# Attention tail: more heads of the output projection done early, head outputs split through an SBUF copy with GpSimd, new pacing of the fill and tail work

A Trainium2 kernel in Tile, reviewed for correctness before it was run.

## The reference

~~~python
import math, functools
import jax, jax.numpy as jnp
from jax import lax
import numpy as np
D_MODEL = 1024
BATCH = 1
SEQ = 1024
DEPTH = 2
PLE_DIM = 256
N_EVEN = (DEPTH + 1) // 2
N_ODD = DEPTH // 2
A_WIDTH = D_MODEL // 2
A_GROUPS = 4
A_GROUP_DIM = A_WIDTH // A_GROUPS
A_CHUNK = 128
B_HEADS = 4
B_HEAD_DIM = (D_MODEL // 2) // B_HEADS
B_WIDTH = B_HEADS * B_HEAD_DIM
B_CONV = 4
B_CHUNK = 64
C_HEADS = 8
C_HEAD_DIM = D_MODEL // (2 * C_HEADS)
C_VALUE_DIM = 2 * C_HEAD_DIM
Q_BLOCK = 128
D_FF = 4 * D_MODEL
EVEN_IN = 2 * A_WIDTH + 4 * B_WIDTH + 2 * B_HEADS
NORM_EPS = 1e-6
RES_SCALE = 0.5
kernel_name = 'hybrid_gmlp_gdn_diffattn_trunk'
def rms_norm(x, gain):
    xf = x.astype(jnp.float32)
    y = xf * lax.rsqrt(jnp.mean(xf * xf, axis=-1, keepdims=True) + NORM_EPS)
    return (y * gain.astype(jnp.float32)).astype(x.dtype)
def layer_norm(x, gain):
    xf = x.astype(jnp.float32)
    xc = xf - jnp.mean(xf, axis=-1, keepdims=True)
    y = xc * lax.rsqrt(jnp.mean(xc * xc, axis=-1, keepdims=True) + NORM_EPS)
    return (y * gain.astype(jnp.float32)).astype(x.dtype)
def l2_normalize(x):
    xf = x.astype(jnp.float32)
    return xf * lax.rsqrt(jnp.sum(xf * xf, axis=-1, keepdims=True) + NORM_EPS)
def causal_depthwise_conv(x, w):
    k_len, ch = w.shape
    return lax.conv_general_dilated(
        x, w[:, None, :].astype(x.dtype), window_strides=(1,), padding=[(k_len - 1, 0)],
        dimension_numbers=('NWC', 'WIO', 'NWC'), feature_group_count=ch)
def gmlp_spatial_gate(uv, v_gain, w_s, b_s):
    bsz, seq, _ = uv.shape
    u, v = jnp.split(uv, 2, axis=-1)
    v = v.reshape(bsz, seq // A_CHUNK, A_CHUNK, A_GROUPS, A_GROUP_DIM)
    v = layer_norm(v, v_gain.reshape(A_GROUPS, A_GROUP_DIM))
    causal = jnp.tril(jnp.ones((A_CHUNK, A_CHUNK), dtype=bool))
    w = jnp.where(causal, w_s, 0.0)
    s = jnp.einsum('gts,bnsgc->bntgc', w, v) + b_s.T[None, None, :, :, None]
    return u * s.reshape(bsz, seq, A_WIDTH)
def chunk_gated_delta_rule(q, k, v, g, beta):
    bsz, seq, heads, dk = q.shape
    dv = v.shape[-1]
    c = B_CHUNK
    n = seq // c
    f32 = jnp.float32
    def chunks(t):
        t = t.astype(f32).reshape((bsz, n, c, heads) + t.shape[3:])
        return jnp.moveaxis(t, 3, 1)
    q, k, v, g, beta = chunks(q), chunks(k), chunks(v), chunks(g), chunks(beta)
    gc = jnp.cumsum(g, axis=-1)
    causal = jnp.tril(jnp.ones((c, c), dtype=bool))
    strict = jnp.tril(jnp.ones((c, c), dtype=bool), k=-1)
    diff = gc[..., :, None] - gc[..., None, :]
    decay = jnp.where(causal, jnp.exp(jnp.where(causal, diff, 0.0)), 0.0)
    k_beta = k * beta[..., None]
    v_beta = v * beta[..., None]
    a = jnp.where(strict, jnp.einsum('bhnid,bhnjd->bhnij', k_beta, k) * decay, 0.0)
    t_mat = a + jnp.eye(c, dtype=f32)
    solve = functools.partial(lax.linalg.triangular_solve, left_side=True, lower=True,
                              unit_diagonal=True)
    u = solve(t_mat, v_beta)
    w = solve(t_mat, k_beta * jnp.exp(gc)[..., None])
    qk = jnp.einsum('bhnid,bhnjd->bhnij', q, k) * decay
    q_dec = q * jnp.exp(gc)[..., None]
    k_dec = k * jnp.exp(gc[..., -1:] - gc)[..., None]
    g_last = jnp.exp(gc[..., -1])
    xs = tuple(jnp.moveaxis(t, 2, 0) for t in (q_dec, k_dec, u, w, qk, g_last))
    def step(state, inp):
        q_c, k_c, u_c, w_c, qk_c, gl_c = inp
        v_new = u_c - jnp.einsum('bhck,bhkv->bhcv', w_c, state)
        o_c = (jnp.einsum('bhck,bhkv->bhcv', q_c, state)
               + jnp.einsum('bhij,bhjv->bhiv', qk_c, v_new))
        state = state * gl_c[..., None, None] + jnp.einsum('bhck,bhcv->bhkv', k_c, v_new)
        return state, o_c
    state0 = jnp.zeros((bsz, heads, dk, dv), f32)
    _, o = lax.scan(step, state0, xs)
    return jnp.transpose(o, (1, 0, 3, 2, 4)).reshape(bsz, seq, heads, dv)
def gated_deltanet(qkv, z, beta_logit, a_logit, conv_w, a_log, dt_bias, out_gain):
    bsz, seq, _ = qkv.shape
    qkv = jax.nn.silu(causal_depthwise_conv(qkv, conv_w))
    q, k, v = jnp.split(qkv, 3, axis=-1)
    shp = (bsz, seq, B_HEADS, B_HEAD_DIM)
    q = l2_normalize(q.reshape(shp)) * (B_HEAD_DIM ** -0.5)
    k = l2_normalize(k.reshape(shp))
    v = v.reshape(shp)
    beta = jax.nn.sigmoid(beta_logit.astype(jnp.float32))
    g = -jnp.exp(a_log.astype(jnp.float32)) * jax.nn.softplus(
        a_logit.astype(jnp.float32) + dt_bias.astype(jnp.float32))
    o = chunk_gated_delta_rule(q, k, v, g, beta).astype(qkv.dtype)
    o = rms_norm(o, out_gain) * jax.nn.silu(z.reshape(shp))
    return o.reshape(bsz, seq, B_WIDTH)
def alibi_slopes(heads):
    return 2.0 ** (-8.0 * jnp.arange(1, heads + 1, dtype=jnp.float32) / heads)
def diff_attention(qkv, q_gain, k_gain, lam_params, sub_gain, lam_init):
    bsz, seq, _ = qkv.shape
    q, k, v = jnp.split(qkv, 3, axis=-1)
    q = rms_norm(q.reshape(bsz, seq, C_HEADS, 2, C_HEAD_DIM), q_gain) * (C_HEAD_DIM ** -0.5)
    k = rms_norm(k.reshape(bsz, seq, C_HEADS, 2, C_HEAD_DIM), k_gain)
    v = v.reshape(bsz, seq, C_HEADS, C_VALUE_DIM)
    lp = lam_params.astype(jnp.float32)
    lam = jnp.exp(jnp.sum(lp[0] * lp[1])) - jnp.exp(jnp.sum(lp[2] * lp[3])) + lam_init
    slopes = alibi_slopes(C_HEADS)[None, :, None, None, None]
    nblk = seq // Q_BLOCK
    qb = jnp.moveaxis(q.reshape(bsz, nblk, Q_BLOCK, C_HEADS, 2, C_HEAD_DIM), 1, 0)
    kpos = jnp.arange(seq)
    def attend(args):
        q_blk, blk = args
        qpos = blk * Q_BLOCK + jnp.arange(Q_BLOCK)
        dist = (qpos[:, None] - kpos[None, :]).astype(jnp.float32)
        logits = jnp.einsum('bqhrd,bkhrd->bhrqk', q_blk, k).astype(jnp.float32) - slopes * dist
        logits = jnp.where(dist >= 0, logits, -jnp.inf)
        probs = jax.nn.softmax(logits, axis=-1)
        attn = probs[:, :, 0] - lam * probs[:, :, 1]
        return jnp.einsum('bhqk,bkhe->bqhe', attn.astype(v.dtype), v)
    o = lax.map(attend, (qb, jnp.arange(nblk)))
    o = jnp.moveaxis(o, 0, 1).reshape(bsz, seq, C_HEADS, C_VALUE_DIM)
    o = rms_norm(o, sub_gain) * (1.0 - lam_init)
    return o.reshape(bsz, seq, C_HEADS * C_VALUE_DIM)
def setup_inputs(seed: int = 0) -> dict:
    key = jax.random.key(seed)
    ks = jax.random.split(key, 32)
    f32 = jnp.float32
    def normal(k, shape, scale):
        return jax.random.normal(k, shape, f32) * scale
    def gain(k, shape):
        return 1.0 + 0.1 * jax.random.normal(k, shape, f32)
    dt = jnp.exp(jax.random.uniform(ks[9], (N_EVEN, B_HEADS), f32,
                                    minval=math.log(1e-3), maxval=math.log(1e-1)))
    return {
        'x': normal(ks[0], (BATCH, SEQ, D_MODEL), 1.0),
        'p': normal(ks[1], (DEPTH, BATCH, SEQ, PLE_DIM), 1.0),
        'ln_mix_e': gain(ks[2], (N_EVEN, D_MODEL)),
        'w_in_e': normal(ks[3], (N_EVEN, D_MODEL, EVEN_IN), D_MODEL ** -0.5),
        'gmlp_v_gain': gain(ks[4], (N_EVEN, A_WIDTH)),
        'gmlp_ws': normal(ks[5], (N_EVEN, A_GROUPS, A_CHUNK, A_CHUNK), A_CHUNK ** -0.5),
        'gmlp_bs': gain(ks[6], (N_EVEN, A_GROUPS, A_CHUNK)),
        'gdn_conv': normal(ks[7], (N_EVEN, B_CONV, 3 * B_WIDTH), B_CONV ** -0.5),
        'gdn_a_log': jnp.log(jax.random.uniform(ks[8], (N_EVEN, B_HEADS), f32, minval=1.0, maxval=16.0)),
        'gdn_dt_bias': dt + jnp.log(-jnp.expm1(-dt)),
        'gdn_out_gain': gain(ks[10], (N_EVEN, B_HEAD_DIM)),
        'w_out_e': normal(ks[11], (N_EVEN, A_WIDTH + B_WIDTH, D_MODEL), (A_WIDTH + B_WIDTH) ** -0.5 * RES_SCALE),
        'ln_mix_o': gain(ks[12], (N_ODD, D_MODEL)),
        'w_qkv_o': normal(ks[13], (N_ODD, D_MODEL, 3 * C_HEADS * C_VALUE_DIM), D_MODEL ** -0.5),
        'attn_q_gain': gain(ks[14], (N_ODD, C_HEAD_DIM)),
        'attn_k_gain': gain(ks[15], (N_ODD, C_HEAD_DIM)),
        'diff_lambda': normal(ks[16], (N_ODD, 4, C_HEAD_DIM), 0.1),
        'attn_sub_gain': gain(ks[17], (N_ODD, C_VALUE_DIM)),
        'w_out_o': normal(ks[18], (N_ODD, C_HEADS * C_VALUE_DIM, D_MODEL), (C_HEADS * C_VALUE_DIM) ** -0.5 * RES_SCALE),
        'ln_mlp': gain(ks[19], (DEPTH, D_MODEL)),
        'w_mlp1': normal(ks[20], (DEPTH, D_MODEL, D_FF), D_MODEL ** -0.5),
        'w_mlp2': normal(ks[21], (DEPTH, D_FF, D_MODEL), D_FF ** -0.5 * RES_SCALE),
        'ln_ple': gain(ks[22], (DEPTH, D_MODEL)),
        'w_ple_gate': normal(ks[23], (DEPTH, D_MODEL, D_MODEL), D_MODEL ** -0.5),
        'w_ple_proj': normal(ks[24], (DEPTH, PLE_DIM, D_MODEL), PLE_DIM ** -0.5 * RES_SCALE),
    }
def reference(x, p, ln_mix_e, w_in_e, gmlp_v_gain, gmlp_ws, gmlp_bs, gdn_conv, gdn_a_log,
              gdn_dt_bias, gdn_out_gain, w_out_e, ln_mix_o, w_qkv_o, attn_q_gain, attn_k_gain,
              diff_lambda, attn_sub_gain, w_out_o, ln_mlp, w_mlp1, w_mlp2, ln_ple, w_ple_gate,
              w_ple_proj):
    split_at = [2 * A_WIDTH, 2 * A_WIDTH + 3 * B_WIDTH, 2 * A_WIDTH + 4 * B_WIDTH,
                2 * A_WIDTH + 4 * B_WIDTH + B_HEADS]
    h = x
    for layer in range(DEPTH):
        i = layer // 2
        if layer % 2 == 0:
            hn = rms_norm(h, ln_mix_e[i])
            proj = hn @ w_in_e[i]
            a_uv, b_qkv, b_z, b_beta, b_a = jnp.split(proj, split_at, axis=-1)
            a_out = gmlp_spatial_gate(jax.nn.gelu(a_uv), gmlp_v_gain[i], gmlp_ws[i], gmlp_bs[i])
            b_out = gated_deltanet(b_qkv, b_z, b_beta, b_a, gdn_conv[i], gdn_a_log[i],
                                   gdn_dt_bias[i], gdn_out_gain[i])
            h = h + jnp.concatenate([a_out, b_out], axis=-1) @ w_out_e[i]
        else:
            hn = rms_norm(h, ln_mix_o[i])
            lam_init = 0.8 - 0.6 * math.exp(-0.3 * layer)
            o = diff_attention(hn @ w_qkv_o[i], attn_q_gain[i], attn_k_gain[i], diff_lambda[i],
                               attn_sub_gain[i], lam_init)
            h = h + o @ w_out_o[i]
        hn = rms_norm(h, ln_mlp[layer])
        h = h + jnp.square(jax.nn.relu(hn @ w_mlp1[layer])) @ w_mlp2[layer]
        gate = jax.nn.sigmoid(rms_norm(h, ln_ple[layer]) @ w_ple_gate[layer])
        h = h + (p[layer] @ w_ple_proj[layer]) * gate
    return h
_drawn_inputs = setup_inputs
def setup_inputs(seed=0):
    import zlib
    import numpy as np
    out = dict(_drawn_inputs(seed))
    spreads = {}
    factors = {'gmlp_v_gain': 3.496,
     'attn_q_gain': 3.067,
     'attn_k_gain': 3.262,
     'ln_ple': 5.002,
     'diff_lambda': 3.143}
    for name, (base, spread) in spreads.items():
        noise = np.random.default_rng([zlib.crc32(name.encode()), seed]).standard_normal(out[name].shape)
        drawn = base * np.exp(spread * noise) if base else spread * noise
        out[name] = __import__('jax').numpy.asarray(drawn.astype(out[name].dtype))
    for name, factor in factors.items():
        out[name] = (out[name] * factor).astype(out[name].dtype)
    return out
~~~

## The kernel before

This version passed the check below.

Parts that the change does not touch are left out, as marked.

~~~python
import contextlib
import functools
import itertools
import math
from contextlib import ExitStack
import concourse.bass as bass
import concourse.tile as tile
from concourse import mybir
from concourse.masks import make_identity
F32 = mybir.dt.float32
F32R = mybir.dt.float32r
AF = mybir.ActivationFunctionType
ALU = mybir.AluOpType
AX = mybir.AxisListType
PSUM = bass.MemoryType.PSUM
DRAM = bass.MemoryType.DRAM
P = 128
D = 1024
S = 1024
KT = D // P
NT = S // P
HT = 512
EPS = 1e-6
TB = 4
RB = 8
AHEAD = 7
WB = 12
EARLY = 3000
LAG = 3
KA = (6, 5)
MARKS = ((64, 50), (192, 141), (228, 168))
TAIL = 210
FILLA, FILLB, FILLC, FILLD = 62, 36, 28, 29
IDLE = 5
SYSTEMS = "k0 k1,k2 k3 d0,d1 s0,d2 s1 k4,d3 s2 k5,s3 k6 k7 d4,d5 s4,d6 s5,d7 s6,s7,,,,,".split(",")
FILLS = (20, 20, 20, 20, 26, 26, 28, 28)
def f32(ap):
    return ap.bitcast(F32)
class Ordered:
    def __init__(self, tc):
        self.tc, self.engine = tc, tc.nc.tensor
        self.fill = False
        self.start(0)
    def start(self, lag):
        self.lag, self.last, self.before = lag, None, [None] * lag
        self.floor = None
    def slot(self):
        self.before.append(self.last)
    def behind(self, inst, mark):
        self.tc.add_manual_dep(inst.ins, mark, mybir.DependencyInfo(mybir.DependencyClass.NoSync, mybir.DependencyReason.DATA), reason="order of issue")
    def _next(self, inst):
        self.mark = inst.ins.name
        if self.floor:
            self.behind(inst, self.floor)
        if not self.lag:
            return
        if not self.fill:
            self.last = inst.ins
        elif self.before[-self.lag] is not None:
            self.behind(inst, self.before[-self.lag].name)
    def matmul(self, *a, **k):
        self._next(self.engine.matmul(*a, **k))
    def transpose(self, *a, **k):
        self._next(self.engine.transpose(*a, **k))
class Weight:
    def __init__(self, T, srcs, nk, m, lo_engine=None, per=2, raws=None):
        self.T, self.srcs, self.nk, self.m, self.per, self.raws = T, srcs, nk, m, per, raws or []
        self.lo_engine = lo_engine or T.nc.vector
        self.tiles = []
        self.pieces = -(-nk // per)
    def split(self, upto=None):
        while len(self.tiles) < min(upto or self.pieces, self.pieces):
            if len(self.raws) == len(self.tiles):
                self.load()
            self.tiles.append(self.T.parts(self.raws[len(self.tiles)], self.lo_engine))
    def load(self):
        ks = slice(len(self.raws) * self.per, min(self.nk, (len(self.raws) + 1) * self.per))
# ... lines 78 to 86 left out
class Trunk:
    def __init__(self, tc, ctx):
        self.tc, self.nc = tc, tc.nc
        nc = self.nc
        self.cp = ctx.enter_context(tc.tile_pool(name="const", bufs=1))
        self.wp = ctx.enter_context(tc.tile_pool(name="w", bufs=2))
        self.hp = ctx.enter_context(tc.tile_pool(name="hs", bufs=1))
        self.tp = ctx.enter_context(tc.tile_pool(name="tmp", bufs=TB))
        self.sp = ctx.enter_context(tc.tile_pool(name="small", bufs=2))
        self.rp = ctx.enter_context(tc.tile_pool(name="region", bufs=1))
        self.ps = ctx.enter_context(tc.tile_pool(name="ps", bufs=2, space=PSUM))
        self.wide = ("mm",)
        self.dp = ctx.enter_context(tc.tile_pool(name="dram", bufs=1, space=DRAM))
        self.n = self.turn = 0
        self.pe = Ordered(tc)
        self.ident = self.cp.tile([P, P], F32, name="ident")
        make_identity(nc, self.ident)
        self.ones = self.cp.tile([P, 1], F32, name="ones")
        nc.vector.memset(self.ones, 1.0)
        self.mhalf = self.cp.tile([P, 16], F32, name="mhalf")
        nc.vector.memset(self.mhalf, -0.5)
        warm = self.cp.tile([P, 1], F32, name="warm")
# ... lines 109 to 113 left out
    def tmp(self, cols=HT):
        t = self.tp.tile([P, HT], F32, tag="t", name=self.nm("t"))
        return t if cols == HT else t[:, :cols]
    def slot(self, tag, shape, dt=F32, name="s"):
        return self.rp.tile(shape, dt, tag=tag, name=self.nm(name))
    def aux(self, shape, tag, name):
        return self.ps.tile(shape, F32, tag=tag, name=self.nm(name))
# ... lines 121 to 125 left out
    def raw(self, n, m):
        return self.wp.tile([P, n, m], F32, tag="raw", name=self.nm("raw"), bufs=RB)
    def parts(self, raw, lo_engine):
        hi, lo = (self.wp.tile(list(raw.shape), F32R, tag="w", name=self.nm("w"), bufs=WB) for _ in range(2))
# ... lines 130 to 136 left out
    def stream(self, projs, first=None):
        def load(j):
            if j < len(projs):
                return Weight(self, projs[j].srcs, KT, projs[j].m, projs[j].lo_engine)
        nxt, later = first or load(0), []
        nxt.split()
        for j, cur in enumerate(projs):
            w, nxt = nxt, load(j + 1)
            while first and j == 0 and len(nxt.raws) < nxt.pieces:
                nxt.load()
            for u, after in enumerate(cur.units(w)):
# ... lines 148 to 165 left out
    def hs_parts(self, half, k):
        return [self.hp.tile([P, HT], F32R, tag=f"{u}{half}{k}", name=self.nm(u)) for u in ("hi", "lo")]
    def split(self, src, hi, lo, lo_engine=None):
        self.nc.scalar.copy(hi, src)
        self.split_mark = (lo_engine or self.nc.vector).tensor_tensor(lo, src, f32(hi), ALU.subtract).ins.name
        return hi, lo
    def put_h(self, k, half, h, gain):
        nc = self.nc
        hi, lo = self.hs_parts(half, k)
        nc.scalar.activation(hi, h, AF.Copy, scale=gain)
        nc.vector.scalar_tensor_tensor(lo, h, gain, f32(hi), ALU.mult, ALU.subtract)
        self.hs_new[half][k] = (hi, lo)
    def add_square(self, half, h):
        nc = self.nc
        if self.sqs[half] is None:
            self.sqs[half] = self.sp.tile([P, HT], F32, tag=f"sqs{half}", name=self.nm("sqs"), bufs=1)
# ... lines 182 to 189 left out
    def rms(self, half, sqs, ms=None, rows=True, far=False):
        nc = self.nc
        if ms is None:
# ... lines 193 to 195 left out
            ms = self.sp.tile([P, 4], F32, tag="ms", name=self.nm("ms"))
            nc.vector.tensor_scalar(ms, pt[:, 0:4], 1.0 / D, EPS, ALU.mult, ALU.add)
        r = self.sp.tile([P, 4], F32, tag=f"r{half}", name=self.nm("r"))
        nc.gpsimd.tensor_tensor(r, ms, self.mhalf[:, 0:4], ALU.pow)
        rb = None
        if rows and far:
            d = self.dp.tile([4, P], F32, name=self.nm("rd"))
            nc.sync.dma_start(d.rearrange("t p -> p t"), r)
            rb = self.sp.tile([P, HT], F32, tag=f"rb{half}", name=self.nm("rb"), bufs=1)
            nc.sync.dma_start(rb, d.rearrange("t p -> (t p)").partition_broadcast(P))
        elif rows:
# ... lines 207 to 209 left out
            rb = self.sp.tile([P, HT], F32, tag=f"rb{half}", name=self.nm("rb"), bufs=1)
            nc.scalar.copy(rb, pb)
        return r, rb
    def mlp(self, x, x_tags, gain, w1, w2, gain_next, h_dram, p, last):
        nc = self.nc
        NCH = 8
# ... lines 216 to 223 left out
        def operands():
            t3 = []
            for k in range(4):
                for m in (k, 4 + k):
                    self.normed(x[1][m], m, 1, gain)
                tt(x12[k], x22[k], x12[k], ALU.subtract)
                t3.append(self.split(x12[k], *self.hs_parts(1, k)))
            t2 = large(("A4", "A5"))
# ... lines 232 to 235 left out
            def make_t4():
                for k in range(4):
                    tt(x21[k], x21[k], x11[k], ALU.subtract)
                t4 = [self.split(x21[k], *t) for k, t in enumerate(large((x_tags[1][0], x_tags[0][0])))]
                t1s.extend(tt(self.tmp(), x22[k], x11[k], ALU.subtract) for k in range(4))
                return t4
            def make_t1():
# ... lines 243 to 245 left out
        gd = [[self.dp.tile([2, P, HT], F32, name=self.nm("gd")) for _ in range(NCH)] for _ in range(7)]
# ... lines 247 to 256 left out
        def product(raws, b, ps=None):
            a = [self.parts(raw, nc.vector) for raw in raws]
            new = not ps
            ps = ps or [self.mm_ps() for _ in range(2)]
            for i in range(2):
                for k in range(4):
                    self.mm3(ps[i], [y[:, k % 2, i * P : (i + 1) * P] for y in a[k // 2]], b[k], new and k == 0, k == 3, not new)
                marks.append(self.pe.mark)
            return ps
# ... lines 266 to 273 left out
        def places(c):
            o = 2 * (c % 2)
            us[c], g11s[c] = tiles((f"c{o}", f"c{o + 1}"), "u"), tiles((f"c{4 + o}", f"c{5 + o}"), "g")
            return us[c], g11s[c]
        def front(c, away=None):
            u, g11 = (tiles(("c8", "c9"), "u"), tiles(("c10", "c11"), "g")) if away else places(c)
            ps = product(block(c, 0, 0), b11)
            for i in range(2):
                nc.scalar.copy(u[i], ps[i])
            product(block(c, 0, 1), b21, ps)
            for i in range(2):
                relu2(g11[i], ps[i])
            for i, t in enumerate((*u, *g11) if away else ()):
                nc.sync.dma_start(away[i], t)
        def sums(c):
            s1 = self.slot("B", [P, 2, 2, 256], F32, "s1")
# ... lines 290 to 301 left out
        def work():
            g12, g21, g22 = (tiles((f"c{8 + 2 * i}", f"c{9 + 2 * i}"), "g") for i in range(3))
            v, g2 = ([self.sp.tile([P, HT], F32, tag=f"{n}{h}", name=self.nm("v"), bufs=1) for n in ("sqs", "rb")] for h in range(2))
# ... lines 305 to 383 left out
        away = {c: self.dp.tile([4, P, HT], F32, name=self.nm("away")) for c in (2, 3, 4)}
# ... lines 385 to 410 left out
        NK = 16
        keep = {}
        def kept(half, k):
            return self.hp.tile([P, 1, HT], F32, tag=f"{('hi', 'lo')[k % 2]}{half}{k // 2}", name=self.nm("keep"))
# ... lines 415 to 557 left out
    def ple_out(self, pT, acc, gain, wg, wpj, out):
        nc = self.nc
        o = out.rearrange("(t p) f -> p t f", p=P)
        rh = self.sp.tile([P, NT], F32, tag="rh", name=self.nm("rh"))
        nc.vector.tensor_scalar(rh[:, 0:4], self.r[0], 0.5, None, ALU.mult)
        a11, a12, a22 = self.hs[0][0:4], self.hs[0][4:], self.hs[1][4:]
        R = range(4)
# ... lines 565 to 574 left out
        def right(n, make):
            b = []
            for k in R:
# ... lines 578 to 580 left out
                else:
                    hi, lo = (self.wp.tile([P, 1, HT], F32R, tag="w", name=self.nm("w"), bufs=WB)[:, 0] for _ in range(2))
# ... lines 583 to 633 left out
        u = [self.sp.tile([P, HT], F32, tag=f"rb{h}", name=self.nm("u"), bufs=1) for h in range(2)]
        u.append(self.sp.tile([P, HT], F32, tag="sqs0", name=self.nm("u"), bufs=1))
# ... lines 636 to 639 left out
        u.append(self.sp.tile([P, HT], F32, tag="sqs1", name=self.nm("u"), bufs=1))
# ... lines 641 to 653 left out
        s1, s2 = ([self.hp.tile([P, HT], F32, tag=f"{n}1{k}", name=self.nm("s")) for k in R] for n in ("hi", "lo"))
# ... lines 655 to 679 left out
        v = [self.hp.tile([P, HT], F32, tag=f"hi1{k}", name=self.nm("v")) for k in R]
# ... lines 681 to 706 left out
    def load_x(self, rows, half, gain, h_dram):
        nc = self.nc
        ss = self.sp.tile([P, 2, 4], F32, tag="ssx", name=self.nm("ssx"))
        junk = self.slot("B", [P, 2, HT], F32, "junk")
        def keep(k, ps):
            xt = self.slot(f"c{k % 4}", [P, HT], F32, "xt")
            (nc.vector.tensor_copy if k % 4 else nc.scalar.copy)(xt, ps)
            nc.sync.dma_start(h_dram[k, :, half * HT : (half + 1) * HT], xt)
        def squares(i, u):
# ... lines 716 to 734 left out
        with contextlib.nullcontext() if half else self.tc.high_priority(EARLY):
            for i in range(0 if half else 4):
                squares(i // 2, i % 2)
            ms = self.sp.tile([P, 4], F32, tag="ms", name=self.nm("ms"))
# ... lines 739 to 744 left out
    def attn_consts(self, q_gain, k_gain, lam, sub_gain, lam_init):
        nc, cp = self.nc, self.cp
        qg = cp.tile([P, 1], F32, name="qg")
        kg = cp.tile([P, 1], F32, name="kg")
# ... lines 749 to 752 left out
        sg = cp.tile([P, 1], F32, name="sg")
        nc.sync.dma_start(sg, sub_gain.rearrange("(p o) -> p o", o=1))
        nc.vector.tensor_scalar(sg, sg, 1.0 - lam_init, None, ALU.mult)
        lp = self.tmp(256)
        nc.sync.dma_start(lp, lam.rearrange("a b -> (a b)").partition_broadcast(P))
# ... lines 758 to 760 left out
        e = cp.tile([P, 2], F32, name="lame")
# ... lines 762 to 764 left out
        nl = cp.tile([P, 1], F32, name="nlam")
        nc.vector.tensor_tensor(nl, e[:, 1:2], e[:, 0:1], ALU.subtract)
        nc.vector.tensor_scalar(nl, nl, -lam_init, None, ALU.add)
        self.qg, self.kg, self.sg, self.nlam = qg, kg, sg, nl
    def attention(self, w_qkv, w_out, gain_next, h_dram):
        nc = self.nc
        NB = NT
        hs, r = list(self.hs), list(self.r)
        self.mixed = [[None] * KT, [None] * KT]
        al = self.slot("B", [P, S], F32, "al")
        inst = nc.gpsimd.iota(al, pattern=[[1, S]], base=-(S - P), channel_multiplier=-1, allow_small_or_imprecise_dtypes=True)
        self.pe.behind(inst, self.mlp_mark)
        nc.gpsimd.affine_select(al, al, pattern=[[-1, S]], base=S - P, channel_multiplier=1, compare_op=ALU.is_ge, fill=-1.0e30)
        e2 = self.sp.tile([P, NT], F32, tag="rh", name="e2")
        for h in range(2):
# ... lines 780 to 782 left out
        o_dram = self.dp.tile([7, 2, 2, P, HT], F32, name="o_dram")
        def tok(t):
            return t // 4, slice((t % 4) * P, (t % 4 + 1) * P)
        def proj(label, srcs, t2s, evac):
            def units(w):
                for t2 in t2s:
                    ps = self.mm_ps()
                    for i in range(2):
                        h, c = tok(2 * t2 + i)
                        for k in range(KT):
                            self.mm3(ps[:, 256 * i : 256 * (i + 1)], [x[:, c] for x in hs[h][k]], w.at(k), k == 0, k == KT - 1)
                            if k == 3 or (k == 7 and i == 0):
                                yield None
                    yield evac(t2, ps)
            n = 256 // len(srcs)
            return Proj(label, [(ap, i * n) for i, ap in enumerate(srcs)], 256, units, 4 * len(t2s), nc.gpsimd)
        def proj_qk(hd, qk):
            def evac(t2, ps):
# ... lines 801 to 805 left out
                ss = self.sp.tile([P, 2, 4], F32, tag="ss", name=self.nm("ss"))
                nc.vector.tensor_reduce(ss, sq.rearrange("p (t g d) -> p t g d", t=2, g=4), AX.X, ALU.add)
                nc.vector.scalar_tensor_tensor(ss, ss, 1.0 / 64, e2[:, 2 * t2 : 2 * t2 + 2].unsqueeze(2).to_broadcast([P, 2, 4]), ALU.mult, ALU.add)
                f = self.sp.tile([P, 8], F32, tag="ssf", name=self.nm("ssf"))
                nc.gpsimd.tensor_tensor(f, ss.rearrange("p t g -> p (t g)"), self.mhalf[:, 0:8], ALU.pow)
                def scale():
                    for i in range(2):
                        nc.vector.tensor_tensor(
                            qk[i][t2 // 2][:, 2 * (t2 % 2) : 2 * (t2 % 2) + 2, :].rearrange("p t (g d) -> p t g d", d=64),
                            ps.rearrange("p (t i g d) -> p t i g d", t=2, i=2, d=64)[:, :, i],
                            f.rearrange("p (t i g) -> p t i g", t=2, i=2)[:, :, i].unsqueeze(3).to_broadcast([P, 2, 2, 64]), ALU.mult)
                return scale
            return proj(f"qk{hd}", [w_qkv[:, i * D + hd * P : i * D + (hd + 1) * P] for i in range(2)], range(4), evac)
        def proj_v(pr, hf, out):
            def evac(t2, ps):
                if len(out) == pr:
                    out.append(self.slot(f"A{pr % 2}", [P, NT, 256], F32, "v"))
                for i in range(2):
                    t = 2 * t2 + i
                    nc.scalar.activation(out[pr][:, t, :], ps[:, 256 * i : 256 * (i + 1)], AF.Copy, scale=r[t // 4][:, t % 4 : t % 4 + 1])
            return proj(f"v{pr}", [w_qkv[:, 2 * D + pr * 256 : 2 * D + (pr + 1) * 256]], (2 * hf, 2 * hf + 1), evac)
        half = (slice(0, 64), slice(64, P))
# ... lines 828 to 836 left out
        def begin(hd):
            qk = qks[hd]
            ks = self.slot(f"A{2 + hd % 2}", [P, 2, S], F32R, "ks")
            def put_k(hf):
# ... lines 841 to 843 left out
                for r in range(2):
                    own, other = half[r], half[1 - r]
                    dst = ks[:, r, hf * HT : (hf + 1) * HT]
                    nc.scalar.activation(dst[own], pt[own], AF.Copy, scale=self.kg[own])
                    nc.vector.scalar_tensor_tensor(dst[other], pt[own], self.kg[own], f32(dst[own]), ALU.mult, ALU.subtract)
            def put_q(b2):
                pt = self.aux([P, HT], "tr", "tr")
# ... lines 851 to 854 left out
                for r in range(2):
                    own, other = half[r], half[1 - r]
                    nc.scalar.activation(qh[own, r], pt[own, 0 : 2 * P], AF.Copy, scale=self.qg[own])
                    nc.vector.tensor_copy(qh[other, r], f32(qh[own, r]))
                    nc.vector.scalar_tensor_tensor(ql[own, r], pt[own, 0 : 2 * P], self.qg[own], f32(qh[own, r]), ALU.mult, ALU.subtract)
                return qh, ql
            put_k(0)
            heads[hd] = [ks, put_k, put_q, put_q(0)]
        class Block:
            def __init__(me, hd, b):
# ... lines 865 to 867 left out
                if b == 0:
                    heads[hd] += [
                        self.sp.tile([P, NB, 2], F32, tag="sums", name=self.nm("sums")),
                        self.sp.tile([P, NB], F32, tag="osq", name=self.nm("osq"))]
                me.sums, me.osq = heads[hd][4:6]
                me.nm = self.sp.tile([P, 2, 2], F32, tag="nm", name=self.nm("nm"))
            def logits(me, r):
# ... lines 875 to 884 left out
                for c in range(nch):
# ... lines 886 to 889 left out
                    nc.vector.tensor_tensor_reduce(
                        out=lg[:, k0:k1], in0=ps[:, : k1 - k0], in1=al[:, u0 + k0 : u0 + k1], scale=-1.0,
                        scalar=3.0e38 if c == 0 else nm[:, r, 0:1], op0=ALU.add, op1=ALU.min, accum_out=nm[:, r, c : c + 1])
                nc.scalar.activation(lg[:, :n], lg[:, :n], AF.Exp, bias=nm[:, r, nch - 1 : nch], scale=-1.0, accum_out=me.sums[:, b, r : r + 1])
            def combine(me):
                b, n, sums = me.b, me.n, me.sums
                rs = self.sp.tile([P, 1], F32, tag="rs", name=self.nm("rs"))
# ... lines 897 to 899 left out
            def transpose(me):
                me.aT = []
                for c in range((me.n + HT - 1) // HT):
# ... lines 903 to 906 left out
                    me.aT.append(self.slot(next(aT_tag), [P, HT], F32, "aT"))
                    nc.scalar.copy(me.aT[c][:, : (k1 - k0) * P], pt[:, : (k1 - k0) * P])
            def value(me):
                hd, b = me.hd, me.b
                if b % 4 == 0:
                    os[hd].append(self.slot(f"c{6 + b // 4}", [P, 4, P], F32, "o"))
                o, v = os[hd], vs[hd // 2]
                po = self.aux([P, P], "sc", "po")
                for k in range(b + 1):
                    self.pe.matmul(po, lhsT=me.aT[k // 4][:, (k % 4) * P : (k % 4 + 1) * P], rhs=v[:, k, (hd % 2) * P : (hd % 2 + 1) * P], start=k == 0, stop=k == b)
                nc.vector.tensor_copy(o[b // 4][:, b % 4, :], po)
                sq = self.tmp(P)
                nc.scalar.activation(sq, po, AF.Square, accum_out=me.osq[:, b : b + 1])
                if b % 4 < 3:
                    return
                hf, osq = b // 4, me.osq
                bs = slice(4 * hf, 4 * hf + 4)
                c0 = self.sp.tile([P, 4], F32, tag="c0", name=self.nm("c0"))
                nc.vector.reciprocal(c0, me.sums[:, bs, 0])
                nc.vector.tensor_tensor(osq[:, bs], osq[:, bs], c0, ALU.mult)
                nc.vector.tensor_tensor(osq[:, bs], osq[:, bs], c0, ALU.mult)
                nc.vector.tensor_scalar(osq[:, bs], osq[:, bs], 1.0 / P, EPS, ALU.mult, ALU.add)
                f = self.sp.tile([P, 4], F32, tag="of", name=self.nm("of"))
                nc.gpsimd.tensor_tensor(f, osq[:, bs], self.mhalf[:, 0:4], ALU.pow)
                nc.gpsimd.tensor_tensor(f, f, c0, ALU.mult)
                nc.gpsimd.tensor_tensor(o[hf], o[hf], f.unsqueeze(2).to_broadcast([P, 4, P]), ALU.mult)
                if hd < 7:
                    waiting.append((me.g, hd, hf))
        def put_o(hd, hf, o):
            away = hd < 7
            pt = self.aux([P, HT], "tr", "tr")
            for t in range(4):
                self.pe.transpose(pt[:, t * P : (t + 1) * P], o[:, t, :], self.ident)
            if away:
                hi = self.slot(f"c{6 + hf}", [P, HT], F32R, "ohi")
                lo = self.tp.tile([P, HT], F32R, tag="t", name=self.nm("olo"))
            else:
                hi, lo = parts(hf, hd)
            nc.scalar.activation(hi, pt, AF.Copy, scale=self.sg)
            nc.vector.scalar_tensor_tensor(lo, pt, self.sg, f32(hi), ALU.mult, ALU.subtract)
            if away:
                nc.sync.dma_start(o_dram[hd, hf, 0], f32(hi))
                nc.sync.dma_start(o_dram[hd, hf, 1], f32(lo))
        def parts(hf, i):
            self.mixed[hf][i] = [self.hp.tile([P, HT], F32R, tag=f"{n}{hf}{i}", name=self.nm("o" + n)) for n in ("hi", "lo")]
            return self.mixed[hf][i]
        def fetch_o(hf, i):
            for j, t in enumerate(parts(hf, i)):
                nc.sync.dma_start(f32(t), o_dram[i, hf, j])
        waiting = []
        qks, vs, os = [[] for _ in range(8)], [], [[] for _ in range(8)]
        projs = [proj_v(0, 0, vs), proj_qk(0, qks[0]), proj_v(0, 1, vs)]
        for hd in range(1, 8):
            projs.append(proj_qk(hd, qks[hd]))
            if hd < 7:
                projs.append(proj_v((hd + 1) // 2, (hd + 1) % 2, vs))
        fill = self.stream(projs)
        for _ in range(24):
            next(fill)
        begin(0)
        marks = [(0, 0), *MARKS]
        state = [0, 0]
        def pump():
            i = state[0] = state[0] + 1
            for (i0, u0), (i1, u1) in zip(marks, marks[1:]):
                if i0 < i <= i1:
                    want = u0 + (u1 - u0) * (i - i0) / (i1 - i0)
                    while state[1] < want:
                        next(fill)
                        state[1] += 1
            if i > TAIL and (state[1] < 168 or i % 4):
                next(tail, None)
        def tails():
            for hf in range(2):
                while state[1] < 160 + 8 * hf:
                    yield
                for i in range(KA[hf]):
                    fetch_o(hf, i)
            for hf in range(2):
                yield from self.mix_part(hf, KA[hf], w_out, h_dram)
        tail = tails()
        blocks = []
        for g in range(8 * NB + 2):
            if g < 8 * NB:
                hd, b = divmod(g, NB)
                blocks.append(Block(hd, b))
                blocks[g].logits(0)
            if 0 < g <= 8 * NB:
                blocks[g - 1].combine()
            pump()
            if g < 8 * NB and b % 2 and b < NB - 1:
                q = heads[hd][2]((b + 1) // 2)
            if g > 1:
                blocks[g - 2].transpose()
            pump()
            if g < 8 * NB:
                if b == 3 - (hd < 7):
                    heads[hd][1](1)
                blocks[g].logits(1)
            pump()
            if g > 1:
                blocks[g - 2].value()
            pump()
            if waiting and waiting[0][0] < g - 2:
                _, i, hf = waiting.pop(0)
                put_o(i, hf, os[i][hf])
            if g < 8 * NB:
                if b % 2 and b < NB - 1:
                    heads[hd][3] = q
                if b == 6 + (hd == 6) and hd < 7:
                    begin(hd + 1)
        for _ in tail:
            pass
        for i, hf in ((5, 1), (6, 0), (6, 1)):
            fetch_o(hf, i)
        put_o(7, 0, os[7][0])
        put_o(7, 1, os[7][1])
    def mix_part(self, h, n, w_out, h_dram):
        nc = self.nc
        cols = slice(h * HT, (h + 1) * HT)
        for m in range(KT):
            if m % 2 == 0:
                w = self.weight(w_out[0 : n * P, m * P : (m + 2) * P], n, 256)
            res = self.tmp()
            nc.sync.dma_start(res, h_dram[m, :, cols])
            ps = self.mm_ps()
            for k in range(n):
                self.mm3(ps, w.at(k, slice((m % 2) * P, (m % 2 + 1) * P)), self.mixed[h][k], k == 0, k == n - 1)
                if k % 2:
                    yield
            nc.vector.tensor_tensor(res, res, ps, ALU.add)
            nc.sync.dma_start(h_dram[m, :, cols], res)
    def mix_out(self, h, acc, w_out, h_dram, gain_next, k0=0, late=0):
        nc = self.nc
        cols = slice(h * HT, (h + 1) * HT)
        n = KT - k0
        wide = 256 if n == KT else 512
        pss, place = {}, {}
        order = [(m, i) for m in range(KT) for i in range(n)]
        if late:
            order[: 2 * n] = sorted(order[: 2 * n], key=lambda o: (o[1] >= n - late, o))
        for m, i in order:
            ml = m % (wide // P)
            if i == 0:
                if ml == 0:
                    w = self.weight(w_out[k0 * P :, m * P : m * P + wide], n, wide, per=512 // wide)
                a = place[m] = acc(m)
                nc.sync.dma_start(a, h_dram[m, :, cols])
                pss[m] = self.mm_ps()
            a, ps = place[m], pss[m]
            k = (i + late) % n
            if h == 1 and k0 and (m, i) == (5, 0):
                self.pe.floor = self.rb_mark
            self.mm3(ps, w.at(k, slice(ml * P, (ml + 1) * P)), self.mixed[h][k0 + k], i == 0, i == n - 1)
# ... lines 1061 to 1069 left out
        if h == 0:
# ... lines 1071 to 1073 left out
            for m in range(KT):
# ... lines 1075 to 1078 left out
                hi, lo = self.hs_new[0][m] = self.hs_parts(0, m)
                nc.scalar.copy(hi, a)
                lows.append(nc.vector.tensor_tensor(lo, a, f32(hi), ALU.subtract).ins.name)
        yield
    def normed(self, a, m, h, gain):
        self.nc.vector.scalar_tensor_tensor(a, a, gain[:, m : m + 1], self.rb[h], ALU.mult, ALU.mult)
        return a
    def even_mix(self, first, rows_of_rest, rest_of_x, w_in, ws, bs, conv, a_log, dt_bias, v_gain, o_gain, masks, w_out, gain_next, h_dram):
        nc = self.nc
        NC = NT
        G = 4
        HD = 128
        mk = self.cp.tile([P, 192], F32, name="mk")
# ... lines 1092 to 1104 left out
        U, V = carve([P, P], 0), carve([P, P], 0)
# ... lines 1106 to 1117 left out
        z_dram = self.dp.tile([NC, P, 512], F32, name="z_dram")
# ... lines 1119 to 1133 left out
        tails = carve([P, 12, 3])
        state = self.slot("c7", [P, G, HD], F32, "state")
        nc.vector.memset(state, 0.0)
        hi_sums = self.cp.tile([P, NC * G], F32R, name="hi_sums")
        def gates():
            nc.scalar.activation(nea, nea, AF.Exp)
            nc.scalar.activation(hb, ba[:, :, 0:4], AF.Tanh, scale=0.5)
            nc.vector.tensor_scalar(beta, hb, 0.5, 0.5, ALU.mult, ALU.add)
            nc.vector.tensor_scalar(hb, beta, 0.5, None, ALU.mult)
# ... lines 1143 to 1153 left out
            nc.scalar.activation(eg.rearrange("p a c h -> p a (c h)"), pg, AF.Exp)
            parts = self.tmp(P).rearrange("p (k q x) -> p k q x", k=2, q=2)
            hi = hi_sums
            nc.scalar.copy(hi, pg[:, 0])
            for k in range(2):
                nc.scalar.copy(parts[:, k, 0], f32(hi))
                nc.vector.tensor_tensor(parts[:, k, 1], pg[:, 0], f32(hi), ALU.subtract)
            pt = aux([P, P], "aux", "pgt")
            self.pe.transpose(pt, parts.rearrange("p k q x -> p (k q x)"), self.ident)
            nc.scalar.copy(own[64:P], pt[64:P])
            other = self.tmp(P)
            nc.vector.memset(other[64:P], 1.0)
# ... lines 1166 to 1176 left out
        def proj_qkv(i, j, hfs):
            def units(w):
                for hf in hfs:
# ... lines 1180 to 1187 left out
                    for ml in range(2):
# ... lines 1189 to 1202 left out
                        y = self.tmp()
                        nc.scalar.activation(y, cx[:, 3:], AF.Copy, scale=conv[:, 3, m : m + 1])
                        for tap in range(3):
                            nc.vector.scalar_tensor_tensor(y, cx[:, tap : tap + HT], conv[:, tap, m : m + 1], y, ALU.mult, ALU.add)
                        th = self.tmp()
                        nc.scalar.activation(th, y, AF.Tanh, scale=0.5)
                        nc.vector.scalar_tensor_tensor(qkv[i, hf][:, m % 4], th, 1.0, y, ALU.add, ALU.mult)
                        made.add((i, hf, m % 4))
# ... lines 1211 to 1213 left out
        def proj_tok(label, w, t2, done):
            wide = w.m > 256
            ps = [] if wide else [self.mm_ps()]
            for i in range(2):
# ... lines 1218 to 1222 left out
                for k in range(KT):
                    self.mm3(o, [x[:, c] for x in hs[t // 4][k]], w.at(k), k == 0, k == KT - 1)
                    if k % 2 and (k < 7 or i == 0):
                        yield None
            yield done(ps if wide else [ps[0][:, 0:256], ps[0][:, 256:512]])
        def proj_z(j):
            def units(w):
                for t2 in range(4):
                    def done(ps):
                        z = self.tmp() if j else self.slot(f"c{2 + t2 % 2}", [P, HT], F32, "z")
                        for i in range(2):
                            if j == 0:
                                nc.vector.tensor_scalar(ba[:, 2 * t2 + i], ps[i][:, 256:264], rt(2 * t2 + i), None, ALU.mult)
                            nc.scalar.activation(z[:, i * 256 : (i + 1) * 256], ps[i][:, 0:256], AF.Copy, scale=rt(2 * t2 + i))
                        th = self.tmp() if j else self.slot(f"c{4 + t2 % 2}", [P, HT], F32, "z")
                        nc.scalar.activation(th, z, AF.Tanh, scale=0.5)
                        nc.vector.scalar_tensor_tensor(z, th, 1.0, z, ALU.add, ALU.mult)
                        nc.gpsimd.tensor_tensor(z.rearrange("p (a d) -> p a d", d=HD), z.rearrange("p (a d) -> p a d", d=HD), bc(og, 4, 1), ALU.mult)
                        nc.sync.dma_start(z_dram[2 * t2 : 2 * t2 + 2, :, j * 256 : (j + 1) * 256].rearrange("t p f -> p t f"), z.rearrange("p (t f) -> p t f", t=2))
                    yield from proj_tok("z", w, t2, done)
# ... lines 1243 to 1245 left out
        uv_dram = self.dp.tile([2, NT, P, 512], F32, name="uv_dram")
        def beside(main, side, every, start=0):
            for n, x in enumerate(main):
                if n >= start and n % every == 0:
                    next(side, None)
                yield x
        def proj_uv(col, j):
            def units(w):
                for t2 in range(4):
                    def done(ps):
                        if (col, j) == (0, 1) and t2 < 2:
                            for i in range(2):
                                nc.scalar.activation(guv[0, 0][:, 2 * t2 + i, 256:512], ps[i], AF.Gelu_apprx_tanh, scale=rt(2 * t2 + i))
                            return
                        t = self.tmp()
                        for i in range(2):
                            nc.scalar.activation(t[:, 256 * i : 256 * (i + 1)], ps[i], AF.Gelu_apprx_tanh, scale=rt(2 * t2 + i))
                        nc.sync.dma_start(uv_dram[col, 2 * t2 : 2 * t2 + 2, :, j * 256 : (j + 1) * 256].rearrange("t p f -> p t f"), t.rearrange("p (t f) -> p t f", t=2))
                    yield from proj_tok("uv", w, t2, done)
# ... lines 1265 to 1272 left out
        def norm_v(hf):
# ... lines 1274 to 1277 left out
            for t2 in range(2):
                ts = slice(2 * t2, 2 * t2 + 2)
                nc.sync.dma_start(gv[:, ts], uv_dram[1, 4 * hf + 2 * t2 : 4 * hf + 2 * t2 + 2].rearrange("t p f -> p t f"))
                mean = self.sp.tile([P, 2, G], F32, tag="lmean", name=self.nm("mean"))
                var = self.sp.tile([P, 2, G], F32, tag="lvar", name=self.nm("var"))
# ... lines 1283 to 1290 left out
                rv = self.sp.tile([P, 2, G], F32, tag="lrv", name=self.nm("rv"))
# ... lines 1292 to 1330 left out
        def put_ab(hf, k, pt):
            hi = self.hp.tile([P, HT], F32R, tag=f"hi{hf}{k}", name=self.nm("ahi"))
            lo = self.hp.tile([P, HT], F32R, tag=f"lo{hf}{k}", name=self.nm("alo"))
# ... lines 1334 to 1344 left out
        spill = self.dp.tile([NC, 2, P, G * P], F32, name="spill")
        diag = self.dp.tile([2, 2, 2, NC // 2, G, 32, 32], F32, name="diag")
        am_dram = self.dp.tile([2, NC // 2 * G, P, P], F32, name="am_dram")
        xt_dram = self.dp.tile([2, NC // 2 * G, P, P], F32, name="xt_dram")
# ... lines 1349 to 1357 left out
        def inverse_length(l2, name, n=1):
            nc.vector.tensor_scalar(l2, l2, 4 * EPS, None, ALU.add)
            rn = self.sp.tile([P, n * G], F32, tag=name, name=self.nm(name), bufs=3)
# ... lines 1361 to 1368 left out
        def scale(hf):
            cs = slice(4 * hf, 4 * hf + 4)
            rk = inverse_length(flat(lengths[hf]), "rk", 4).rearrange("p (c h) -> p c h", h=G)
            sc = scales[hf] = self.sp.tile([P, 4, G], F32, tag="sc", name=self.nm("sc"), bufs=2)
# ... lines 1373 to 1376 left out
        def keys(c):
# ... lines 1378 to 1381 left out
            if c % 4 == 0:
                lengths[c // 4] = self.sp.tile([P, 4, G], F32, tag="l2k", name=self.nm("l2"), bufs=2)
# ... lines 1384 to 1510 left out
        def prep(c):
# ... lines 1512 to 1530 left out
            l2 = self.sp.tile([P, G], F32, tag="l2", name=self.nm("l2"))
# ... lines 1532 to 1574 left out
        def emit_out(c, o, vn, rq):
            sq = vn
            nc.scalar.activation(sq, o, AF.Square)
            so = self.sp.tile([P, G], F32, tag="so", name=self.nm("so"))
# ... lines 1579 to 1582 left out
            fo = self.sp.tile([P, G], F32, tag="fo", name=self.nm("fo"))
# ... lines 1584 to 1650 left out
        SLOTS = ("s", "p", "s", "p", "s", "p")
        def chunk(st, front, n, parts=SLOTS):
            gens = dict(s=st, p=front)
            for what, units in zip(parts, share(n, len(parts))):
# ... lines 1655 to 1695 left out
def trunk(tc, x, p, ln_mix_e, w_in_e, gmlp_v_gain, gmlp_ws, gmlp_bs, gdn_conv, gdn_a_log, gdn_dt_bias, gdn_out_gain,
          w_out_e, ln_mix_o, w_qkv_o, attn_q_gain, attn_k_gain, diff_lambda, attn_sub_gain, w_out_o, ln_mlp, w_mlp1,
          w_mlp2, ln_ple, w_ple_gate, w_ple_proj, masks, out):
    with ExitStack() as ctx:
        T = Trunk(tc, ctx)
        nc = tc.nc
        h_dram = T.dp.tile([KT, P, S], F32, name="h_dram")
# ... lines 1703 to 1714 left out
        cols = T.cp.tile([P, P], F32, name="cols")
# ... lines 1716 to 1771 left out
_INS = ['x', 'p', 'ln_mix_e', 'w_in_e', 'gmlp_v_gain', 'gmlp_ws', 'gmlp_bs', 'gdn_conv', 'gdn_a_log', 'gdn_dt_bias',
        'gdn_out_gain', 'w_out_e', 'ln_mix_o', 'w_qkv_o', 'attn_q_gain', 'attn_k_gain', 'diff_lambda', 'attn_sub_gain',
        'w_out_o', 'ln_mlp', 'w_mlp1', 'w_mlp2', 'ln_ple', 'w_ple_gate', 'w_ple_proj']
_OUTS = [((1, 1024, 1024), 'float32')]
# ... lines 1776 to 1783 left out
def kernel(**inputs):
# ... lines 1785 to 1791 left out
    for name in _INS + ['masks']:
        a = _np.ascontiguousarray(inputs[name]) if name != 'masks' else _masks()
        arrays[f"in_{name}_dram"] = a
        args.append(nc.dram_tensor(f"in_{name}_dram", a.shape, _mybir.dt.from_np(a.dtype), kind="ExternalInput").ap())
    for i, (shape, dtype) in enumerate(_OUTS):
        dt = _mybir.dt.from_np(_np.dtype(dtype))
        args.append(nc.dram_tensor(f"out_{i}_dram", shape, dt, kind="ExternalOutput").ap())
# ... lines 1799 to 1803 left out
~~~

## The change

The change moves more of the attention output projection into the attention loop, so that seven heads of the first token half and six of the second are accumulated by `mix_part` before the last head ends. The projection fill is paced to finish slightly earlier, and tail steps are taken four times in five once it has finished. For heads written to `o_dram`, the scaled output goes to an SBUF tile `u` first. ScalarE then makes the high part and GpSimd the low part, which relieves VectorE, and `put_o` for second halves is moved one trip later.

~~~diff
--- before.py
+++ after.py
@@ -26,10 +26,10 @@
 AHEAD = 7
 WB = 12
 EARLY = 3000
 LAG = 3
-KA = (6, 5)
-MARKS = ((64, 50), (192, 141), (228, 168))
+KA = (7,6)
+MARKS = ((64, 50), (192, 142), (226, 168))
 TAIL = 210
 FILLA, FILLB, FILLC, FILLD = 62, 36, 28, 29
 IDLE = 5
 SYSTEMS = "k0 k1,k2 k3 d0,d1 s0,d2 s1 k4,d3 s2 k5,s3 k6 k7 d4,d5 s4,d6 s5,d7 s6,s7,,,,,".split(",")
@@ -937,17 +937,19 @@
             pt = self.aux([P, HT], "tr", "tr")
             for t in range(4):
                 self.pe.transpose(pt[:, t * P : (t + 1) * P], o[:, t, :], self.ident)
             if away:
-                hi = self.slot(f"c{6 + hf}", [P, HT], F32R, "ohi")
-                lo = self.tp.tile([P, HT], F32R, tag="t", name=self.nm("olo"))
-            else:
-                hi, lo = parts(hf, hd)
+                u = self.slot(f"c{6 + hf}", [P, HT], F32, "ou")
+                hi, lo = [self.tp.tile([P, HT], F32R, tag="t", name=self.nm("o" + n)) for n in ("hi", "lo")]
+                nc.scalar.activation(u, pt, AF.Copy, scale=self.sg)
+                nc.scalar.copy(hi, u)
+                nc.gpsimd.tensor_tensor(lo, u, f32(hi), ALU.subtract)
+                nc.sync.dma_start(o_dram[hd, hf, 0], f32(hi))
+                nc.sync.dma_start(o_dram[hd, hf, 1], f32(lo))
+                return
+            hi, lo = parts(hf, hd)
             nc.scalar.activation(hi, pt, AF.Copy, scale=self.sg)
             nc.vector.scalar_tensor_tensor(lo, pt, self.sg, f32(hi), ALU.mult, ALU.subtract)
-            if away:
-                nc.sync.dma_start(o_dram[hd, hf, 0], f32(hi))
-                nc.sync.dma_start(o_dram[hd, hf, 1], f32(lo))
         def parts(hf, i):
             self.mixed[hf][i] = [self.hp.tile([P, HT], F32R, tag=f"{n}{hf}{i}", name=self.nm("o" + n)) for n in ("hi", "lo")]
             return self.mixed[hf][i]
         def fetch_o(hf, i):
@@ -973,9 +975,9 @@
                     want = u0 + (u1 - u0) * (i - i0) / (i1 - i0)
                     while state[1] < want:
                         next(fill)
                         state[1] += 1
-            if i > TAIL and (state[1] < 168 or i % 4):
+            if i > TAIL and (state[1] < 168 or i % 5):
                 next(tail, None)
         def tails():
             for hf in range(2):
                 while state[1] < 160 + 8 * hf:
@@ -1006,9 +1008,9 @@
             pump()
             if g > 1:
                 blocks[g - 2].value()
             pump()
-            if waiting and waiting[0][0] < g - 2:
+            if waiting and waiting[0][0] <= g - (4 if g % 8 < 5 else 3):
                 _, i, hf = waiting.pop(0)
                 put_o(i, hf, os[i][hf])
             if g < 8 * NB:
                 if b % 2 and b < NB - 1:
@@ -1016,10 +1018,11 @@
                 if b == 6 + (hd == 6) and hd < 7:
                     begin(hd + 1)
         for _ in tail:
             pass
-        for i, hf in ((5, 1), (6, 0), (6, 1)):
-            fetch_o(hf, i)
+        for hf in range(2):
+            for i in range(KA[hf], 7):
+                fetch_o(hf, i)
         put_o(7, 0, os[7][0])
         put_o(7, 1, os[7][1])
     def mix_part(self, h, n, w_out, h_dram):
         nc = self.nc
~~~

## The check

The check is the build for the chip, then a run in the instruction-level simulator with its race detector on. The run must end, and the outputs must be finite and agree with the reference within bounds. The ways it can end:

A. it passes
B. a data race: two accesses to the same memory (SBUF, PSUM or DRAM) that nothing orders, a PSUM bank conflict among them
C. a semaphore race: a wait that different increments can meet, or an increment or clear that is not ordered with a wait and can change what the wait sees
D. deadlock or hang: instructions wait on each other for ever, whether the build finds the cycle, the simulator stops, or the run times out
E. NaN or inf turns up in an output or on the way
F. wrong values: finite, but they differ from the reference by more than the check allows
G. a read of memory that was never written or still holds another tile's data, or an access out of bounds
H. the build refuses the kernel: no space, an operand or instruction that the hardware rules do not allow, or a check of the builder such as low-precision accumulation
I. the chip stops the program with an error

## The review, before the run

**Order of `o_dram` writes and fetches (most doubtful).** `put_o(hd, hf, ...)` writes `o_dram[hd, hf, j]`. `fetch_o(hf, i)` reads `o_dram[i, hf, j]` inside `tails()` as soon as `state[1]` reaches `160 + 8 * hf`. Tile derives dependencies from the order in which the code issues accesses, so each fetch must be issued after its put. Nothing in `tails()` tests that. Only pacing numbers, such as those in `MARKS`, `KA`, `TAIL` and the `waiting` rule, arrange it.

Each trip `g` has four pumps, `i = 4g+1 .. 4g+4`.

First half, new numbers:
- Between 192 and 226, `want = 142 + 26*(i-192)/34`.
- At i=214 it is 158.8, so `state[1]` is 159. At i=215 it is 159.6, so `state[1]` becomes 160.
- 215 is above `TAIL` and `state[1] < 168`, so `next(tail)` runs and issues `fetch_o(0, 0..6)`.
- i=215 is the third pump of trip 53, which comes before `blocks[g - 2].value()`.

Producer of `(6, 0)`:
- It needs block 6*8+3 = 51, whose `value()` runs in trip 53 after that third pump. Only there is `(51, 6, 0)` appended to `waiting`.
- At g=53, `53 % 8 = 5`, and 51 <= 50 is false. At g=54, 51 <= 51 is true.
- `put_o(6, 0)` is therefore issued at the end of trip 54, after the fetch.

So `fetch_o(0, 6)` reads two 128x512 planes of `o_dram` that nothing has written. The later put only gains a write-after-read edge. The final loop cannot repair it, because `range(KA[0], 7)` is `range(7, 7)`, which is empty. `mix_part(0, 7, ...)` then multiplies by `mixed[0][6]`, loaded from that memory.

The old version was safe. `KA[0] = 6` needed only `put_o(5, 0)`, issued at trip 46, while the fetch came at i=217, trip 54. Head 6 was fetched after the loop.

**Second half.** `want` passes 167 at i=225, the first pump of trip 56, and `fetch_o(1, 0..5)` follows. Block 47 gives `put_o(5, 1)` at trip 51 under the new rule (47 <= 51-4). This is safe. `(6, 1)` is put at trip 59 and fetched after the tail, also safe.

**Slots c6/c7.** `o` is read by four transposes before `u` takes the same tag. For hf=0, `u` comes at trip 8hd+6 and the next `o` at 8hd+10. For hf=1, `u` comes at 8hd+11 and the next `o` at 8hd+14. No tile is read after its successor's first write.

**Ring `t`, four slots.** `hi` and `lo` now take two slots, beside one `res` and short-lived squares. Each is released after its DMA, and no cycle is visible.

**`hi0k`/`lo0k` reuse.** The fill has 192 units, 24 of them run first. At `state[1] == 160` only the two second-half `t2` of `qk7` remain, so half 0 of `hs` is no longer read. At 168 all projections are issued.

**Engines and numerics.** GpSimd cannot read PSUM (the Trainium skill, "PSUM — Partial Sum Buffer"). The new code obeys this by giving it `u` and `hi`, both in SBUF. The hi/lo split of the rounded `u` is sound.

**Odd weights.** `n = 7` gives four pieces, eight of the `WB = 12` slots. A piece of one k-tile already occurred with `n = 5`. `mix_out` should now see n=1 and n=2, and `(i + late) % n` stays valid. Its omitted lines are less certain.

**How it shows.** The read is ordered, so the race detector has nothing to report. The bytes were never written, and the simulator holds NaN there. The first wrong event is the unwritten read. If that is not flagged itself, NaN surfaces in the matmuls or the output.

The place that deserves the least trust is `for i in range(KA[hf]): fetch_o(hf, i)` at hf=0, i=6.

A 4%, B 2%, C 1%, D 4%, E 34%, F 3%, G 50%, H 2%, I 0%

Forecast: G

## The result

The version produced NaN or inf.

~~~text
NonfiniteError: o_dram_12232 has 65536 nan elements, 100%
~~~

## The repair

A later version passed the same check. Against the failing version:

~~~diff
--- before.py
+++ after.py
@@ -21,20 +21,20 @@
 NT = S // P
 HT = 512
 EPS = 1e-6
 TB = 4
 RB = 8
 AHEAD = 7
 WB = 12
 EARLY = 3000
 LAG = 3
-KA = (7,6)
-MARKS = ((64, 50), (192, 142), (226, 168))
+KA = (6,5)
+MARKS = ((64, 50), (192, 139), (232, 168))
 TAIL = 210
 FILLA, FILLB, FILLC, FILLD = 62, 36, 28, 29
 IDLE = 5
 SYSTEMS = "k0 k1,k2 k3 d0,d1 s0,d2 s1 k4,d3 s2 k5,s3 k6 k7 d4,d5 s4,d6 s5,d7 s6,s7,,,,,".split(",")
 FILLS = (20, 20, 20, 20, 26, 26, 28, 28)
 def f32(ap):
     return ap.bitcast(F32)
 class Ordered:
     def __init__(self, tc):
@@ -970,19 +970,19 @@
         state = [0, 0]
         def pump():
             i = state[0] = state[0] + 1
             for (i0, u0), (i1, u1) in zip(marks, marks[1:]):
                 if i0 < i <= i1:
                     want = u0 + (u1 - u0) * (i - i0) / (i1 - i0)
                     while state[1] < want:
                         next(fill)
                         state[1] += 1
-            if i > TAIL and (state[1] < 168 or i % 5):
+            if i > TAIL and (state[1] < 168 or i % 4):
                 next(tail, None)
         def tails():
             for hf in range(2):
                 while state[1] < 160 + 8 * hf:
                     yield
                 for i in range(KA[hf]):
                     fetch_o(hf, i)
             for hf in range(2):
                 yield from self.mix_part(hf, KA[hf], w_out, h_dram)
~~~

## Which parts matter

Each of these was run through the same check:

- only the part of the repair at lines 30 to 31 (from `KA = (7,6)`) of the failing version: passed the check
- only the part of the repair at lines 979 to 979 (from `if i > TAIL and (state[1] < 168 or i % 5):`) of the failing version: produced NaN or inf, as before

## Why

The fault is a fetch issued before the put that fills its source. The line that makes it so is `KA = (7,6)`, through `for i in range(KA[hf]): fetch_o(hf, i)` in `tails()`. `tails()` waits only on the projection count, `while state[1] < 160 + 8 * hf`. It never asks whether `put_o` has been issued for the heads it fetches.

The count in the failing version uses pumps `i = 4g+1 .. 4g+4` in trip g:

- Between i=192 and i=226, `want = 142 + 26*(i-192)/34`. It is 158.8 at i=214 and 159.6 at i=215, so `state[1]` reaches 160 at i=215, the third pump of trip 53.
- 215 is above `TAIL` and `state[1]` is below 168, so `next(tail, None)` runs in that pump and issues `fetch_o(0, 0)` to `fetch_o(0, 6)`.
- Head 6, half 0 ends with block 51. Its `value()` runs in trip 53, after that third pump, and only then appends to `waiting`. The new rule needs 51 <= 50 in trip 53 and 51 <= 51 in trip 54, so `put_o(6, 0)` comes at the end of trip 54.

Dependencies follow the order of the code, so the early fetch gets no edge from the later put. The put is held behind the fetch instead. The fetch reads `o_dram[6, 0, j]` unwritten, and the simulator fills such memory with NaN. One such plane is 128 × 512 = 65536 elements, which matches "o_dram_12232 has 65536 nan elements, 100%". The report names `o_dram`, the tensor that the fetch reads, so the NaN appears to be caught at the fetch, before `mix_part` multiplies that data.

Of the repair, the hunk with `KA = (6,5)` and the new `MARKS` passed by itself. The hunk that turns `i % 5` back into `i % 4` still gave NaN by itself. That second line has nothing to do with the fault: while `state[1] < 168` it calls the tail in every pump past `TAIL`, whatever the modulus.

`KA` and `MARKS` were not run apart, but the count separates them:

- With the new `MARKS`, `state[1]` reaches 160 at i=220. That is the fourth pump of trip 54, and it still precedes that trip's `put_o(6, 0)`. `MARKS` alone should therefore still fail (not run).
- With `KA[0] = 6` and the failing `MARKS`, the loop fetches heads 0 to 5 at i=215. The last of them, `put_o(5, 0)`, was issued in trip 46. That should pass (not run).
- `KA[1]` did not need to shrink. With 6, the half-1 fetch waits for 168, reached at i=225 in the failing version (trip 56), and `put_o(5, 1)` comes in trip 51 (not run).

By this count the smallest repair would be `KA = (6, 6)` (not run, and the calls of `mix_out` are in lines left out).

The repair is a cure. `range(KA[hf], 7)` now fetches `(0, 6)` after the main loop, long after its put, so the read has a producer. It adds no guard, however, and the order still rests on the pacing numbers. The `put_o` rewrite with `u` and GpSimd, the changed `waiting` rule and the rewritten final loop all remain in the version that passes.

The message does not name the plane or the instruction. That it is `o_dram[6, 0]` comes from the count.

## On a chip

It would do harm on a chip too: the fetch would load whatever those DRAM bytes held into `mixed[0][6]`, and nothing would make it wait for the put, so head 6's contribution to the first 512 tokens would be computed from those old bytes and not from this run's head output. This rests on the order of issue in the code; what unwritten DRAM holds on a chip is not shown.

## The review in hindsight

The review found the cause. The step that decided it was counting pumps against trips: "`put_o(6, 0)` is therefore issued at the end of trip 54, after the fetch." It also saw that `range(7, 7)` leaves the final loop unable to help, while its count for the second half was not put to the test by itself, since the repair also lowers `KA[1]`.

It chose another letter, G instead of E. The sentence behind that choice was "The first wrong event is the unwritten read. If that is not flagged itself, NaN surfaces in the matmuls or the output." The first half of it is right, and E was left at 34%. It rated a report of the unwritten read under its own name as likelier, and it looked for NaN only in the matmuls or the output, not at the fetch itself. It had itself written that the bytes hold NaN, and the read is ordered and within bounds. The first thing to object could then be a test for NaN on the data the fetch reads, and that is the message that came. No tile was reused under the fetch either.

## What to carry to other kernels

When a change raises how much work is taken early, recount for each fetched item the trip that issues its producer and the trip that issues its consumer, at the exact place within the trip. A wait on one counter (here the projection units) says nothing about another producer (here `put_o`). Where dependencies follow code order, a consumer issued first gets no edge from its producer, and the simulator may report it as NaN in the source tensor. An element count equal to one plane of a tensor helps to identify the transfer.
